# A change to a kernel

A Trainium2 kernel in raw Bass. Each change is traced through the code before it is run; then its result is given, and at the end why.

## The inputs

From the reference program:

~~~python
D_MODEL = 1024
BATCH = 1
SEQ = 1024
DEPTH = 1
HEAD_DIM = 64
ATTN_HEADS = 8
ATTN_W = ATTN_HEADS * HEAD_DIM
CONV_W = 256
MEM_HEADS = 4
MEM_W = MEM_HEADS * HEAD_DIM
MIX_W = ATTN_W + CONV_W + MEM_W
N_MEM = 256
DILATED_PATTERNS = ((128, 1), (512, 4), (2048, 16))
ROPE_THETA = 500000.0
ROT_DIM = HEAD_DIM // 4
CONV_K = 31
FFN_CONV_K = 3
D_FF = 2816
IN_COLS = 3 * ATTN_W + 2 * CONV_W + MEM_W
SPLITS = (ATTN_W, 2 * ATTN_W, 3 * ATTN_W, 3 * ATTN_W + 2 * CONV_W)
NORM_EPS = 1e-6
NEG_INF = -1e30
GRID_W = 64
CTX_LEN = 256
ROPE_THETA_2 = 10000.0
F32 = jnp.float32
A_HEADS = 4
A_QK = HEAD_DIM
A_V = 2 * HEAD_DIM
A_QBLOCK = 128
B_HEADS = 4
B_DK = HEAD_DIM // 2
B_DV = HEAD_DIM
B_GATE_RANK = 16
B_GATE_TAU = 16.0
B_CHUNK = 64
C_HEADS = 4
C_DH = HEAD_DIM
NA_ROWS = 8
NA_COLS = 16
A_WIDTH = A_HEADS * A_V
B_WIDTH = B_HEADS * B_DV
C_WIDTH = C_HEADS * C_DH
MIX_WIDTH = A_WIDTH + B_WIDTH + C_WIDTH
IN_WIDTH = sum(IN_SIZES)
N_GROUPS = 4
EXPERTS_PER_GROUP = 8
TOP_K = 2
def setup_inputs(seed=0):
    out = dict(first_inputs(seed))
    for name, value in second_inputs(seed + 1).items():
        if name != "x":
            out[name + "_2"] = value
    return out
def setup_inputs(seed=0):
    import zlib
    import numpy as np
    out = dict(_drawn_inputs(seed))
    spreads = {}
    factors = {'mix_norm_g': 5.757,
     'mem_norm_g': 8.0,
     'q_norm_g': 8.0,
     'k_norm_g': 8.0,
     'mq_norm_g': 8.0,
     'mk_norm_g': 8.0,
     'conv_dw_b': 4.134,
     'conv_ln_g': 5.199,
     'conv_ln_b': 6.263,
     'ffn_norm_g': 3.53,
     'ffn_dw_b': 3.458,
     'b_mod_2': 2.802,
     'norm1_g_2': 8.0,
     'norm2_g_2': 5.651,
     'diff_lambda_2': 4.728,
     'diff_sub_g_2': 43.133,
     'gla_w_decay_2': 3.892,
     'gla_b_decay_2': 8.0,
     'gla_norm_g_2': 8.0,
     'na_rel_bias_2': 64.0,
     'b_router_group_2': 8.0,
     'b_router_expert_2': 27.761,
     'final_g_2': 8.823}
    for name, (base, spread) in spreads.items():
        noise = np.random.default_rng([zlib.crc32(name.encode()), seed]).standard_normal(out[name].shape)
        drawn = base * np.exp(spread * noise) if base else spread * noise
        out[name] = jnp.asarray(drawn.astype(out[name].dtype))
    for name, factor in factors.items():
        out[name] = (out[name] * factor).astype(out[name].dtype)
    return out
~~~

## The kernel

This version passes the check below. Parts that the changes do not touch are left out, as marked.

~~~python
from contextlib import ExitStack
import numpy as np
import concourse.bass as bass
from concourse import mybir
F32 = mybir.dt.float32
I32 = mybir.dt.int32
U32 = mybir.dt.uint32
U8 = mybir.dt.uint8
ACT = mybir.ActivationFunctionType
ALU = mybir.AluOpType
AX = mybir.AxisListType
P = 128
T = 1024
D = 1024
KD = D // P
NMEM = 256
NCTX = 256
FF = 2816
KF = FF // P
KH = KF // 2
DQ = KH * P
BANK = 512
# ... lines 23 to 35 left out
    def sb(self, name, shape, dt=F32):
        return self.ctx.enter_context(self.nc.sbuf_tensor(f"{self.tag}_{name}", shape, dt))
    def ps(self, name, shape, dt=F32):
        return self.ctx.enter_context(self.nc.psum_tensor(f"{self.tag}_{name}", shape, dt))
    def sem(self, name):
        self.sems.append(self.nc.alloc_semaphore(f"{self.tag}_{name}"))
        return self.sems[-1]
class Steps:
    def __init__(self, eng, sem):
        self.eng, self.sem, self.n, self.i, self.k = eng, sem, 0, None, 0
# ... lines 46 to 65 left out
    def __init__(self, nc, sb, tag, w_dram, K, count, first=0):
        self.dram, self.K, self.count, self.first = w_dram, K, count, first
# ... lines 68 to 82 left out
        for dst, src, sem in self.copies:
            sp.dma_start(dst, src).then_inc(sem, 16)
def attention(nc, tag, cst, pairs, q, keys, v, KT, diff=None, scratch=None, ahead=None):
    out = q
    tiles = T // P
    I = pairs * tiles
# ... lines 89 to 195 left out
                def keep(i, g):
                    t, j = i % tiles, i * ng + g
                    if i % 4 == 0 and i // 4 >= PT and g == 0:
                        act.wait_ge(o_ready, i // 4 - PT + 1)
                    act.wait_ge(t_ready, j + 1)
                    to = groups[g]
                    cuts = [y for y in range(len(to) + 1) if y in (0, len(to)) or to[y][1] != to[y - 1][1] + 1]
                    for a, b in zip(cuts, cuts[1:]):
                        ins = nc.scalar.activation(
                            probT[i // 4 % PT][:, to[a][0], to[a][1]:to[a][1] + b - a, t % 4 * P:(t % 4 + 1) * P],
                            t_banks[j % 2][:, a * P:b * P].rearrange("p (x n) -> p x n", n=P), ACT.Copy)
                    ins.then_inc(t_free, 1)
# ... lines 208 to 229 left out
                def mix(i):
                    a = i % NP
                    if diff is None:
                        dve.wait_ge(p_ready, 2 * i + 2)
                        st.done(V.reciprocal(mixing[:, i, :], den[:, i, :]))
                        V.tensor_tensor(prob[:, a], prob[:, a], mixing[:, i, :].unsqueeze(2).broadcast_to([P, 2, NS]),
                                        ALU.mult).then_inc(d_ready, 1)
                    else:
                        dve.wait_ge(p_ready, 2 * i + 2)
                        st.done(V.reciprocal(mixing[:, i, 0:1], den[:, i, 1:2]))
                        st.done(V.scalar_tensor_tensor(out=mixing[:, i, 1:2], in0=mixing[:, i, 0:1], scalar=diff[0],
                                                       in1=den[:, i, 0:1], op0=ALU.mult, op1=ALU.mult))
                        V.scalar_tensor_tensor(out=prob[:, a, 0, :], in0=prob[:, a, 1, :], scalar=mixing[:, i, 1:2],
                                               in1=prob[:, a, 0, :], op0=ALU.mult, op1=ALU.add).then_inc(d_ready, 1)
# ... lines 244 to 260 left out
    I = pairs * tiles
# ... lines 262 to 366 left out
                def keep(i, u):
                    if i % 4 == 0 and i // 4 >= PT and u == 0:
                        act.wait_ge(o_ready, i // 4 - PT + 1)
                    act.wait_ge(t_ready, 2 * i + u + 1)
                    nc.scalar.activation(probT[:, i // 4 % PT, u, i % 4, :], t_ps[:, u, :], ACT.Copy).then_inc(t_free, 1)
# ... lines 372 to 429 left out
def near_attention(nc, din, cst, q, k, kx, v2, vn, bias, bias_in, scratch, ahead, other, other_den, gain):
    out, v = q, v2[:, :, 512:768]
    pairs, tiles = 2, T // P
    heads, NB_ = 4, bias.shape[1]
    pieces = [(m, x) for m in range(heads) for x in range(2)]
    I = pairs * tiles
# ... lines 436 to 438 left out
    with Phase(nc, "an") as ph:
# ... lines 440 to 447 left out
        rows, eps_sq = ph.sb("rows", [P, heads * TT]), ph.sb("eps_sq", [P, heads * TT])
# ... lines 449 to 451 left out
        vn_in, squared, summed, meaned, rooted, widened, spread_ready, normed = (ph.sem(x) for x in (
            "vn_in", "squared", "summed", "meaned", "rooted", "widened", "spread_ready", "normed"))
        groups = [[(0, x) for x in range(4)], [(1, x) for x in range(4)], [(0, 4), (1, 4)]]
        with nc.Block() as block:
# ... lines 456 to 473 left out
            def _(pe):
                def scores(i):
                    m, t = i // tiles, i % tiles
                    R, C = t // 4, t % 4
# ... lines 478 to 536 left out
                        mm = nc.tensor.transpose(n_ps[:, t * P:(t + 1) * P], sq[:, p, t * P:(t + 1) * P], cst["ident"])
# ... lines 538 to 564 left out
                def keep(i, g):
                    if i % 4 == 0 and i // 4 >= PT and g == 0:
                        act.wait_ge(o_ready, i // 4 - PT + 1)
                    act.wait_ge(t_ready, 3 * i + g + 1)
                    b = i // 4 % PT
                    if g < 2:
                        ins = nc.scalar.activation(probT[:, b, g, i % 4, 0:4 * P], t_ps[:, (3 * i + g) % 2, :], ACT.Copy)
                    else:
                        ins = nc.scalar.activation(probT[:, b, :, i % 4, 4 * P:5 * P],
                                                   t_ps[:, (3 * i + g) % 2, 0:2 * P].rearrange("p (u n) -> p u n", u=2), ACT.Copy)
                    ins.then_inc(t_free, 1)
# ... lines 576 to 628 left out
                def finish(p):
                    m, x = pieces[p]
                    dve.wait_ge(spread_ready, p + 1)
                    half = other[:, m, x * BANK:(x + 1) * BANK]
                    V.scalar_tensor_tensor(out=half, in0=n_ps[:], scalar=gain[:, m:m + 1], in1=half, op0=ALU.mult,
                                           op1=ALU.mult).then_inc(normed, 1)
# ... lines 635 to 660 left out
    pairs = [(4 + 2 * i, 5 + 2 * i) for i in range(5)]
    NP = len(pairs)
    order = [0, 2, 1, 3] + [c for c0, c1 in pairs for c in (c1, c0)]
# ... lines 664 to 671 left out
    half = 15
# ... lines 673 to 689 left out
        diag = spare.rearrange("p (t n) -> p t n", t=TT)
# ... lines 691 to 697 left out
        S = ph.ps("S", [P, T])
# ... lines 699 to 706 left out
        product_done, copied, added, weights_added, tokens_added = (ph.sem(x) for x in (
            "product_done", "copied", "added", "weights_added", "tokens_added"))
# ... lines 709 to 717 left out
        squared, summed, rooted, inverted, heads_ready, step = (ph.sem(s) for s in (
            "squared", "summed", "rooted", "inverted", "heads_ready", "step"))
# ... lines 720 to 1084 left out
                def keep(j):
                    kind, c = tiles[j]
                    dve.wait_ge(tile_done, tile_no(j))
                    if kind == "p":
                        V.tensor_tensor(proj[:, c, :], acc[:, j % 2, :], rstd[:], ALU.mult).then_inc(dve_kept, 1)
                    else:
                        V.tensor_tensor(km[:, c, :], acc[:, j % 2, 0:NMEM], mrstd[:], ALU.mult).then_inc(dve_kept, 1)
# ... lines 1092 to 1163 left out
                    ins = V.tensor_copy(heads[g:g + 8], cst["ident"][g:g + 8, g:g + 8].unsqueeze(2).broadcast_to([8, 8, 64]))
# ... lines 1165 to 1167 left out
                V.tensor_tensor(diag[:], cst["ident"].unsqueeze(1).broadcast_to([P, TT, P]),
                                tok[:].unsqueeze(2).broadcast_to([P, TT, P]), ALU.mult).then_inc(tok_ready, 1)
# ... lines 1170 to 1271 left out
                    V.tensor_tensor(diag[:, 0:2, :], cst["ident"].unsqueeze(1).broadcast_to([P, 2, P]),
                                    mtok[:].unsqueeze(2).broadcast_to([P, 2, P]), ALU.mult).then_inc(mtok_ready, 1)
# ... lines 1274 to 1333 left out
    W = KD * 2 * P
# ... lines 1335 to 1349 left out
        mixed = [hidden[:, 4:8, :], hidden[:, 12:16, :]]
# ... lines 1351 to 1359 left out
        diag = flat[:, 0:T].rearrange("p (t n) -> p t n", t=TT)
# ... lines 1361 to 1370 left out
        done, dve_kept, act_kept, scaled, squared, sum_added, tok_ready, tok_inverted, rstd_ready, step = (ph.sem(s) for s in (
            "done", "dve_kept", "act_kept", "scaled", "squared", "sum_added", "tok_ready", "tok_inverted", "rstd_ready", "step"))
# ... lines 1373 to 1603 left out
                V_.tensor_tensor(diag, cst["ident"].unsqueeze(1).broadcast_to([P, TT, P]),
                                 tok[:].unsqueeze(2).broadcast_to([P, TT, P]), ALU.mult).then_inc(tok_inverted, 1)
# ... lines 1606 to 1666 left out
def down_and_in(nc, din, vecs, cst, h, hidden, V, down_ready, mod, gains, lam_out, pr, pc, v2, vr, h_dram, h_back, ffn_ps):
    tag = "dn"
    a1, ac, a2, shc = gains
    neg_lam, sub_g = lam_out
    TR = TT + 2
    LOW = 7
# ... lines 1673 to 1679 left out
    pairs = [(10, 11), (0, 1), (2, 3), (4, 5), (12, 13), (14, 15), (6, 16)]
    M = len(pairs)
    order = [8, 9] + [c for pair in pairs for c in pair] + [LOW]
    rows = [(0, t) for t in range(TR)] + [(1, t) for t in (TT, TT + 1)] + [(1, t) for t in range(TT)]
    prods = [("h", 8, 1), ("h", 9, 1), ("h", 8, 0), ("h", 9, 0)]
    for m, pair in enumerate(pairs):
# ... lines 1686 to 1690 left out
    NR = 6
# ... lines 1692 to 1696 left out
    with Phase(nc, tag) as ph:
# ... lines 1698 to 1710 left out
        diag = flat[:, 0:T].rearrange("p (t n) -> p t n", t=TT)
# ... lines 1712 to 1727 left out
        down_done, added, turned_b, s14_ready, s2_ready, s3_ready = (ph.sem(s) for s in (
            "down_done", "added", "turned_b", "s14_ready", "s2_ready", "s3_ready"))
# ... lines 1730 to 1734 left out
        swapped = [ph.sem("swapped0"), ph.sem("swapped1")]
        act_kept, c_done, multiplied, summed, squared, sum_added, step = (ph.sem(s) for s in (
            "act_kept", "c_done", "multiplied", "summed", "squared", "sum_added", "step"))
# ... lines 1738 to 1763 left out
        with nc.Block() as block:
# ... lines 1765 to 2005 left out
            def _(act):
# ... lines 2007 to 2037 left out
                for u, (m, a) in enumerate(units):
                    act.wait_ge(multiplied, u + 1)
                    nc.scalar.activation(prod[:, u % 2, :], prod[:, u % 2, :], ACT.Copy,
                                         accum_out=mod[:, m:m + 1, a]).then_inc(summed, 1)
# ... lines 2042 to 2147 left out
                    V_.tensor_tensor(diag[:, 4 * x:4 * x + 4, :], cst["ident"].unsqueeze(1).broadcast_to([P, 4, P]),
                                     t.unsqueeze(2).broadcast_to([P, 4, P]), ALU.mult).then_inc(tok_inverted, 1)
# ... lines 2150 to 2283 left out
                V_.tensor_tensor(cdiag, cst["ident"].unsqueeze(1).broadcast_to([P, 2, P]),
                                 ctok[:].unsqueeze(2).broadcast_to([P, 2, P]), ALU.mult).then_inc(tok_inverted, 1)
# ... lines 2286 to 2298 left out
E_ = 32
BR = 96
GR = BR // 32
NB = 56
NBI = NB + 1
MIN_NB = -(-2 * T // BR)
ROWS = 7
GROUP, GROUPS = 9, 3
TT = T // P
# ... lines 2308 to 2314 left out
def gla_and_out(nc, tag, cst, vecs, din, h, h_dram, gate2, others, w, dec_in, wb, xb, pr, pc, rows, V):
    W = T + NCTX
    C = T // P
# ... lines 2318 to 2321 left out
    out, gate = pr[:, 6:8, :], pr[:, 15:17, :]
    b_dec, gain = vecs["b_dec"], vecs["gla_g"]
    n_out = 2 * KD
    with Phase(nc, tag) as ph:
        z, e, keep_ = (V[:, x * 2 * W:(x + 1) * 2 * W].rearrange("p (a t) -> p a t", a=2) for x in range(3))
        pairs = [V[:, x * 2 * T:(x + 1) * 2 * T].rearrange("p (a t) -> p a t", a=2) for x in range(3)]
# ... lines 2328 to 2333 left out
        S = ph.sb("S", [P, 2, C, 4 * 64])
# ... lines 2335 to 2354 left out
        u_ready, u_used, state_ready, unit_ready, kept_dve, kept_act, o_ready, o_kept = (ph.sem(s) for s in (
            "u_ready", "u_used", "state_ready", "unit_ready", "kept_dve", "kept_act", "o_ready", "o_kept"))
        part_done, part_added = ph.sem("part_done"), ph.sem("part_added")
        squared, summed, rooted, inverted, widened, spread, gated, normed = (ph.sem(s) for s in (
# ... lines 2359 to 2368 left out
        with nc.Block() as block:
# ... lines 2370 to 2455 left out
                        mm = nc.tensor.transpose(ps[:, 2 + j % 2, x * P:(x + 1) * P], src[4 * j + x], cst["ident"])
# ... lines 2457 to 2494 left out
                        mm = nc.tensor.transpose(n_spread[i][:, t * P:(t + 1) * P], wide[:, i, t * P:(t + 1) * P], cst["ident"])
# ... lines 2496 to 2498 left out
            def _(act):
# ... lines 2500 to 2520 left out
                def keep(n, units):
                    m = GLA_HALVES[n - 1]
                    for u in units:
                        act.wait_ge(unit_ready, 4 * n + u + 1)
                        kept_until(act, 4 * n + u - 4)
                        src = ring[u % 2].rearrange("p h (c t) -> p (h c) t", t=P)
                        for r in range(0, P, m):
                            to = r ^ m
                            ins = nc.scalar.activation(at_unit(u // 2, u % 2)[r:r + m, :, to:to + m],
                                                       src[r:r + m, :, to:to + m], ACT.Copy)
                        ins.then_inc(kept_act, 1)
# ... lines 2532 to 2562 left out
            def _(dve):
# ... lines 2564 to 2579 left out
                def arguments(n):
                    m = GLA_HALVES[n - 1]
                    nb = T // (2 * m)
                    half = "p (n h m) -> p n h m"
# ... lines 2584 to 2595 left out
                def keep(n, units):
                    if n in by_act:
                        return
                    mask = cst["ident"] if n == 0 else masks[:, n - 1, :]
                    mask = mask.unsqueeze(1).broadcast_to([P, 8, P])
                    for u in units:
                        dve.wait_ge(unit_ready, 4 * n + u + 1)
                        src = ring[u % 2].rearrange("p h (c t) -> p (h c) t", t=P)
                        dst = at_unit(u // 2, u % 2)
                        if n == 0:
                            ins = V_.scalar_tensor_tensor(out=dst, in0=src, scalar=2.0, in1=mask, op0=ALU.mult, op1=ALU.mult)
                        else:
                            kept_until(dve, 4 * n + u - 4)
                            ins = V_.copy_predicated(dst, mask, src)
                        ins.then_inc(kept_dve, 1)
# ... lines 2611 to 2678 left out
                for i in range(2):
                    dve.wait_ge(squared, i + 1)
                    V_.tensor_tensor(out[:, i, :], out[:, i, :], gate[:, i, :], ALU.mult).then_inc(gated, 1)
                for i in range(2):
                    r_ = n_rows[:, i].rearrange("p t y -> p (t y)")
                    dve.wait_ge(rooted, i + 1)
                    V_.reciprocal(r_, r_).then_inc(inverted, 1)
                    dve.wait_ge(inverted, i + 1)
                    V_.tensor_copy(wide[:, i, :].rearrange("p (t y n) -> p t y n", t=TT, y=2), n_rows[:, i].unsqueeze(
                        3).broadcast_to([P, TT, 2, 64])).then_inc(widened, 1)
# ... lines 2689 to 2695 left out
def route(nc, tag, cst, vecs, din, h, mixed, wb, big, V, mod, a2, r, h2_dram, wu, u_ready, xb, x_ready):
    def m(j):
        return mod[:, j * KD:(j + 1) * KD, 0]
    NR = ROWS
    n = KD
    with Phase(nc, tag) as ph:
        spread = big[:, 0, :].rearrange("p (k n) -> p k n", k=KD)
        sq, ssum = big[:, 2:4, :], big[:, 5, :]
        rows = V[:, 0:NR * T].rearrange("p (x n) -> p x n", x=NR)
# ... lines 2705 to 2713 left out
        lg, pen, le, cand, both, cumx = (carve(TT, x) for x in (36, E_, E_, E_, E_, E_))
# ... lines 2715 to 2719 left out
        std, swapped = r["std"], r["swapped"]
# ... lines 2721 to 2726 left out
        rstd, flag = ph.sb("rstd", [P, TT]), ph.sb("flag", [P, NB])
        which = ph.sb("which", [P, 2 * TT, NB])
        acc = ph.ps("acc", [P, 2, T])
# ... lines 2730 to 2735 stand in the diff
        row_stored = [ph.sem(f"row_stored{u}") for u in range(NR)]
        route_in, final_in, wa_ready, ws_ready, spread_ready, const_ready, row_made, row_kept, ids_kept = (ph.sem(s) for s in (
            "route_in", "final_in", "wa_ready", "ws_ready", "spread_ready", "const_ready", "row_made", "row_kept", "ids_kept"))
        done, half_done, added, squared, sum_added, logits_ready, logits_kept, logits_turned, summed, rooted, rstd_ready = (ph.sem(s) for s in (
            "done", "half_done", "added", "squared", "sum_added", "logits_ready", "logits_kept", "logits_turned", "summed", "rooted", "rstd_ready"))
        turned, evicted, both_ready, pre_ready, first_ready, lanes_ready, ids_ready, exp_in, exp_done, step = (
            ph.sem(s) for s in ("turned", "evicted", "both_ready", "pre_ready", "first_ready", "lanes_ready",
                                "ids_ready", "exp_in", "exp_done", "step"))
# ... lines 2744 to 2747 left out
        with nc.Block() as block:
            @block.sync
            def _(sp):
                sp.dma_start(wr[:], din["w_route"]).then_inc(route_in, 16)
                sp.dma_start(b_row[:], din["b_route"].partition_broadcast(P)).then_inc(route_in, 16)
                sp.dma_start(r["final"], din["final_row"].partition_broadcast(P)).then_inc(final_in, 16)
                for t in range(TT):
                    sp.wait_ge(evicted, t + 1)
                    sp.dma_start(h2_dram[t * P:(t + 1) * P, :], rows[:, t % NR, :]).then_inc(row_stored[t % NR], 16)
                sp.wait_ge(first_ready, 1)
                first = sp.value_load(r["first"][0:1, 0:1], min_val=0, max_val=E_ - 1)
# ... lines 2759 to 2762 left out
                sp.wait_ge(x_ready[0], 16)
# ... lines 2764 to 2769 left out
            def _(pe):
                def logits(k, x):
                    pe.wait_ge(added, k + 1 if k < n - 1 else n + x)
# ... lines 2773 to 2782 left out
                def token_sums(x):
# ... lines 2784 to 2787 left out
                    mm.then_inc(summed, 1)
# ... lines 2789 to 2794 left out
                for j in range(n):
                    if j >= 2:
                        pe.wait_ge(added, j - 1)
# ... lines 2798 to 2829 left out
                        mm = nc.tensor.transpose(acc[:, t % 2, k * P:(k + 1) * P], h[:, k, t * P:(t + 1) * P], cst["ident"])
                    mm.then_inc(turned, 1)
                pe.wait_ge(both_ready, 1)
                nc.tensor.matmul(pre_ps, cst["before"], both.rearrange("p t e -> p (t e)"), start=True, stop=False)
                nc.tensor.matmul(pre_ps, cst["ones"], cumx.rearrange("p t e -> p (t e)"), start=False, stop=True)
                nc.tensor.matmul(tot_ps, cst["ones"], total, start=True, stop=True).then_inc(pre_ready, 1)
                for x in range(2 * TT):
                    pe.wait_ge(lanes_ready, x // TT + 1)
                    mm = nc.tensor.matmul(listed_ps, which[:, x, :], lanes[:, x, 0:BR], start=(x == 0), stop=(x == 2 * TT - 1))
                mm.then_inc(listed_ready, 1)
                pe.wait_ge(evicted, TT)
                pe.wait_ge(block_made, 1)
# ... lines 2842 to 2847 stand in the diff
                    act.wait_ge(added, j + 1)
                    if j >= 3:
                        act.wait_ge(sum_added, j - 1)
                    nc.scalar.activation(ssum if j == 0 else sq[:, j % 2, :], h[:, j, :], ACT.Square).then_inc(squared, 1)
                    if j == 2:
                        act.wait_ge(row_made, 1)
                        row = S.rearrange("p c n -> p (c n)")
                        nc.scalar.activation(r["gate5"][0:BR], row[0:BR, 0:8 * BR], ACT.Copy)
# ... lines 2856 to 2861 left out
                for x in range(2):
                    s = slice(x * BANK, (x + 1) * BANK)
                    act.wait_ge(added, n + x)
                    if x == 0:
                        act.wait_ge(sum_added, n - 2)
                    nc.scalar.activation(sq[:, j % 2, s], h[:, j, s], ACT.Square).then_inc(squared, 1)
                    act.wait_ge(logits_ready, x + 1)
                    nc.scalar.activation(lgT[:, s], S[:, x, :], ACT.Copy).then_inc(logits_kept, 1)
                act.wait_ge(summed, 2)
                nc.scalar.activation(std, tok_ps, ACT.Sqrt, bias=cst["eps"], scale=1.0 / D).then_inc(rooted, 1)
                act.wait_ge(rstd_ready, 1)
                for t in range(TT):
# ... lines 2874 to 2876 left out
                    nc.scalar.activation(rows[:, t % NR, :], acc[:, t % 2, :], ACT.Copy, scale=rstd[:, t:t + 1]).then_inc(
# ... lines 2878 to 2882 left out
            def _(pool):
                nc.gpsimd.memset(xb[0:BR], 0.0).then_inc(x_cleared, 1)
# ... lines 2885 to 2888 left out
                for u in range(2):
                    pool.indirect_dma_start(xb[0:BR, u, :], None, h2_dram,
                                            bass.IndirectOffsetOnAxis(ap=r["ids"][0:BR, u:u + 1], axis=0),
                                            bounds_check=T - 1, oob_is_err=False).then_inc(x_ready[u], 16)
            @block.vector
            def _(dve):
# ... lines 2895 to 2898 left out
                def add_square(k):
                    dve.wait_ge(squared, k + 1)
# ... lines 2901 to 2916 left out
                ident = cst["ident"].unsqueeze(1).broadcast_to([P, KD, P])
                V_.memset(wa[:, :, 36:64], 0.0)
                V_.tensor_tensor(halves[:], cst["ident"][:, 0:36], cst["ident"][:, 64:100], ALU.add)
                V_.tensor_tensor(wa[:, :, 0:36], wr[:], wide(a2, 36), ALU.mult).then_inc(wa_ready, 1)
# ... lines 2921 to 2938 left out
                for x in range(2):
# ... lines 2940 to 2943 left out
                    dve.wait_ge(squared, n + x)
# ... lines 2945 to 2947 left out
                dve.wait_ge(rooted, 1)
                V_.reciprocal(rstd[:], std).then_inc(rstd_ready, 1)
# ... lines 2950 to 2958 left out
                for g in range(4):
                    last = V_.tensor_tensor(le[:, :, g * 8:g * 8 + 8], lg[:, :, 4 + g * 8:12 + g * 8],
# ... lines 2961 to 2983 left out
                V_.tensor_copy(r["first"], one_bex).then_inc(first_ready, 1)
# ... lines 2985 to 2996 left out
                    st.done(V_.tensor_tensor(here, wide(blkf[:, a], NB), cst["block"].unsqueeze(1).broadcast_to([P, TT, NB]),
                                             ALU.is_equal))
# ... lines 2999 to 3007 left out
                st.done(V_.tensor_copy(r["count"], cnt))
# ... lines 3009 to 3012 left out
                V_.tensor_copy(listed[:], listed_ps).then_inc(listed_kept, 1)
                dve.wait_ge(block_turned, 1)
                V_.tensor_copy(r["block"][0:1, :], block_ps).then_inc(block_kept, 1)
                dve.wait_ge(ids_ready, 1)
                st.done(V_.tensor_scalar(flag[0:BR], ids_ps[0:BR], -float(T), -float(T), ALU.is_ge, ALU.mult))
# ... lines 3018 to 3024 stand in the diff
    with Phase(nc, tag) as ph:
# ... lines 3026 to 3033 stand in the diff
        x_ps = ps[:, 0:2, :].rearrange("p a (k n) -> p (a k) n", n=P)
        up_ps, y_ps = ps[:, 2:4, :], ps[:, 4:6, :]
# ... lines 3036 to 3042 stand in the diff
        idx_set, turned, xT_ready, up_done, silu_done, hid_ready, h_turned, hT_ready, y_done, y_kept = (ph.sem(x) for x in (
            "idx_set", "turned", "xT_ready", "up_done", "silu_done", "hid_ready", "h_turned", "hT_ready", "y_done",
            "y_kept"))
        gates_ready, summed, scaled, added, mixed, squared, rooted, inverted, finished, step = (ph.sem(x) for x in (
            "gates_ready", "summed", "scaled", "added", "mixed", "squared", "rooted", "inverted", "finished", "step"))
        def used(eng):
            return eng.value_load(r["count"][0:1, 0:1], min_val=1, max_val=NB)
        def used_pairs(eng):
            return eng.value_load(r["count"][0:1, 1:2], min_val=1, max_val=NB // 2)
        with nc.Block() as block:
            @block.sync
            def _(sp):
# ... lines 3055 to 3075 left out
                                load_down(i, 0, i * 2)
                pairs = used_pairs(sp)
                load_down(pairs - 1, 1, pairs * 2 - 1)
# ... lines 3079 to 3088 stand in the diff
            def _(pool):
                nb = used(pool)
                pool.sem_inc(y_free, 2)
                pool.sem_inc(row_set, 1)
                def gather(i, u, nth):
                    nc.gpsimd.tensor_copy(idx[:, u:u + 1], ids[:, bass.ds(i * 2 + u, 1)]).then_inc(idx_set, 1)
                    pool.wait_ge(idx_set, nth)
                    pool.sem_inc(pool_seen, 1)
                    pool.indirect_dma_start(xb[0:BR, u, :], None, h2_dram,
# ... lines 3098 to 3113 stand in the diff
                gather(1, 1, 2)
                pool.wait_ge(turned, 4)
                gather(2, 0, 3)
                scatter(0, 0)
                with pool.Fori(2, NB // 2) as i:
# ... lines 3119 to 3136 left out
            def _(pe):
# ... lines 3138 to 3146 left out
                def turn(i, u):
                    pe.wait_ge(x_ready[u], i * 16 + 16)
                    pe.wait_ge(xT_ready, i * 2 + (u + 1))
                    for k in range(KD):
                        mm = nc.tensor.transpose(x_ps[:, k, 0:BR], xb[0:BR, u, k * P:(k + 1) * P], cst["ident"][0:BR, 0:BR])
                    mm.then_inc(turned, 1)
                def product(i, u, s, first=False):
# ... lines 3154 to 3156 left out
                    pe.wait_ge(u_ready[2 * s + u], i * 16 + 16)
# ... lines 3158 to 3171 left out
                def down(i, u):
                    pe.wait_ge(hT_ready, i * 2 + (u + 2))
                    pe.wait_ge(d_ready[u], i * 16 + 16)
                    pe.wait_ge(y_kept, i * 2 + (u + 1))
                    for c in range(2):
                        for k in range(KH):
                            def rows(g):
# ... lines 3179 to 3193 stand in the diff
                product(0, 0, 1)
                product(0, 1, 0)
# ... lines 3196 to 3215 left out
                pairs = used_pairs(pe)
                turn_hidden(pairs - 1, 1)
# ... lines 3218 to 3228 stand in the diff
                    act.sem_inc(s, n)
                def keep_x(i, u, first=False):
                    act.wait_ge(turned, i * 2 + (u + 2))
                    act.wait_ge(up_done, i * 2 + (u + 1))
                    for k in range(KD):
                        ins = nc.scalar.activation(xT[:, u, k, :], x_ps[:, k, 0:BR], ACT.Identity, bias=shift[:, k:k + 1],
                                                   scale=a2[:, k:k + 1])
                        if first:
                            ins.then_inc(first_xT, 1)
                    if first:
# ... lines 3239 to 3241 left out
                        ins.then_inc(xT_ready, 1)
                def silu(i, u):
# ... lines 3244 to 3259 stand in the diff
                        with act.Fori(0, GROUP) as j:
                            i = act.snap(o * GROUP + j + 1)
# ... lines 3262 to 3282 stand in the diff
            def _(dve):
                nb = used(dve)
                dve.sem_inc(hid_ready, 1)
                dve.sem_inc(hT_ready, 1)
                dve.sem_inc(y_kept, 1)
                def weigh():
                    st = Steps(dve, step)
                    g4, top, gate, V_ = r["g4"], r["top"], r["gate"], nc.vector
# ... lines 3291 to 3293 left out
                    st.done(V_.reciprocal(gate[:, 0], low[:]))
                    st.done(V_.tensor_tensor(gate[:, 1], gate[:, 0], top, ALU.mult))
                    st.done(V_.tensor_tensor(low[:], gate[:, 1], gate[:, 0], ALU.subtract))
                    st.done(V_.tensor_tensor(low[:], low[:], r["swapped"], ALU.mult))
# ... lines 3298 to 3304 stand in the diff
                    nc.vector.tensor_copy(hT[:], h_ps[:]).then_inc(hT_ready, 1)
                def multiply(i, u):
# ... lines 3307 to 3309 left out
                    nc.vector.tensor_tensor(hid[:, 1, :], hid[:, 0, :], up_ps[:, 1, 0:W], ALU.mult).then_inc(hid_ready, 1)
                def keep_y(i, u):
# ... lines 3312 to 3314 left out
                    nc.vector.tensor_tensor(y[:, u, 0:2 * W].rearrange(by_group, g=GR, c=2),
                                            y_ps[:, :, 0:W].rearrange("p c (g n) -> p g c n", g=GR),
                                            r["gate5"].rearrange(by_group, g=GR, c=2), ALU.mult).then_inc(y_kept, 1)
# ... lines 3318 to 3333 left out
                pairs = used_pairs(dve)
# ... lines 3335 to 3337 left out
                for t in range(PET, TT):
                    dve.wait_ge(scaled, t - PET + 1)
                    row = rows[:, t % ROWS, :]
# ... lines 3341 to 3366 stand in the diff
                return ctx.enter_context(nc.sbuf_tensor(name, shape, dt))
            diff_den = sb("diff_den", [P, 4 * TT, 2])
# ... lines 3369 to 3376 left out
def experts_block(nc, din, cst, vecs, h, h_dram, mod, a2, big, pc, vr, V, w_o2, dec_in, out, stack):
    with ExitStack() as outer:
# ... lines 3379 to 3390 stand in the diff
        u_ready = [nc.alloc_semaphore(f"{half}_ready{u}") for half in ("gate", "up") for u in range(2)]
        x_ready = [nc.alloc_semaphore("x_ready0"), nc.alloc_semaphore("x_ready1")]
        with nc.sbuf_tensor("wb", [P, KD, 2 * P], F32) as wb:
# ... lines 3394 to 3400 stand in the diff
    f = np.float32
    ident = np.eye(P, dtype=f)
# ... lines 3403 to 3405 left out
    def logs(count):
        return -np.where(count > 0, np.log(np.maximum(count, 1)), NEG).astype(f)
# ... lines 3408 to 3424 left out
    small = {"ones": np.ones((P, P), f), "ident": ident, "window64": window64, "window128": window128,
# ... lines 3426 to 3431 left out
def program(nc, din, out, upto=99):
    small, tables = constants()
    with ExitStack() as ctx:
        def sb(name, shape, dt=F32):
            return ctx.enter_context(nc.sbuf_tensor(name, shape, dt))
# ... lines 3437 to 3453 left out
        a1, ac, a2, shc = (sb(x, [P, KD]) for x in ("a1", "ac", "a2", "shc"))
        with ExitStack() as stack:
            def inner(name, shape, dt=F32):
                return stack.enter_context(nc.sbuf_tensor(name, shape, dt))
            big = inner("big", [P, KF, T])
# ... lines 3459 to 3498 left out
def lay_out(x):
# ... lines 3500 to 3506 left out
    small, tables = constants()
# ... lines 3508 to 3528 left out
def more(x, d, v, tables, col, wtiles, wrows):
# ... lines 3530 to 3546 left out
    d["gla_masks"] = np.stack([((i // (2 * m_) == j // (2 * m_)) & (i // m_ != j // m_)).astype(np.uint8) for m_ in GLA_HALVES],
                              axis=1)
# ... lines 3549 to 3561 left out
    def by_half(w, halves):
        e, rows, width = w.shape
        return np.ascontiguousarray(w.reshape(e, rows // P, P, halves, width // halves).transpose(0, 3, 2, 1, 4)).reshape(
            e, halves, P, -1)
    order = [c * BANK + g * P + i for g in range(GR) for c in range(2) for i in range(P)]
# ... lines 3567 to 3593 left out
~~~

## The check

Each version is built for the chip and then run in the instruction-level simulator with its race detector on. The run must end, and the outputs must be finite and agree with the reference within bounds. A version can fail by a data race, a semaphore race, a deadlock, NaN or inf, wrong values, a read of memory that it has not written, or a refusal by the build. The simulator fills memory that was never written with NaN and refuses most reads of bytes that still belong to an earlier tile.

## Change 1, to the kernel above

~~~diff
--- before.py
+++ after.py
@@ -2730,6 +2730,7 @@
         S = ph.ps("S", [P, 2, BANK])
         Q = ph.ps("Q", [P, BANK])
         const_ps, tot_ps, ids_ps, tok_ps, pre_ps = Q[:, 0:36], Q[:, 64:96], Q[:, 128:128 + NB], Q[:, 200:208], Q[:, 256:512]
+        third_ps = S[:, 0, 0:2 * 64].rearrange("p (g n) -> p g n", g=2)
         lt_ps = S[:, 0, 0:TT * 36].rearrange("p (t e) -> p t e", t=TT)
         lgT = ph.sb("lgT", [P, T])
         listed_ps, listed = S[0:NB, 1, 0:BR], ph.sb("listed", [NB, BR])
@@ -2842,6 +2843,9 @@
                 nc.tensor.matmul(block_ps, bex[0:NB], cst["ident"][0:NB, 0:NB], start=True, stop=True).then_inc(block_turned, 1)
                 pe.wait_ge(listed_kept, 1)
                 nc.tensor.transpose(ids_ps[0:BR], listed[:], cst["ident"][0:NB, 0:NB]).then_inc(ids_ready, 1)
+                for g in range(1, GR):
+                    mm = nc.tensor.transpose(third_ps[0:32, g - 1, 0:NB], listed[:, 32 * g:32 * g + 32], cst["ident"][0:NB, 0:NB])
+                mm.then_inc(ids_ready, 1)
             @block.scalar
             def _(act):
                 for j in range(n - 1):
@@ -3018,7 +3022,9 @@
                 V_.scalar_tensor_tensor(out=r["ids"][0:BR, 0:NB], in0=ids_ps[0:BR], scalar=2.0 * T, in1=flag[0:BR], op0=ALU.add,
                                         op1=ALU.add).then_inc(ids_kept, 1)
                 V_.tensor_scalar(r["rows"][0:BR, :], ids_ps[0:BR], 2.0 * T, None, ALU.add)
-def experts(nc, tag, cst, din, r, ids, h2_dram, y_dram, wu, u_ready, xb, x_ready, f0, f1, y, hid, a2, shift, h, rows, out):
+                dve.wait_ge(ids_ready, 2)
+                V_.tensor_scalar(r["thirds"][0:32], third_ps[0:32, :, 0:NB], 2.0 * T, None, ALU.add)
+def experts(nc, tag, cst, din, r, ids, h2_dram, tables, wu, u_ready, xb, x_ready, f0, f1, y, hid, a2, shift, h, rows, out):
     H = 512
     KH = H // P
     PET = 4
@@ -3026,8 +3032,11 @@
         ph.sems += u_ready + x_ready
         wd = ph.sb("wd", [P, 2, KH, D])
         xT = ph.sb("xT", [P, 2, KD, BR])
-        idx, row_at = ph.sb("idx", [P, 2], I32), ph.sb("row_at", [P, 2], I32)
+        idx, row_at, third_at = ph.sb("idx", [P, 2], I32), ph.sb("row_at", [P, 2], I32), ph.sb("third_at", [P, 2, 2, 1], I32)
         W = 4 * BR
+        SCATTERS = 1 + GR
+        y_wide, y_rest = tables
+        order = [t for pair in zip(range(PET), range(PET, TT)) for t in pair]
         hT = ph.sb("hT", [P, GR, P])
         ss, rms, low, pg = (ph.sb(x, [P, TT]) for x in ("ss", "rms", "low", "pg"))
         ps = ph.ps("ps", [P, 8, BANK])
@@ -3036,7 +3045,7 @@
         h_ps = ps[:, 6, 0:GR * P].rearrange("p (k n) -> p k n", n=P)
         sum_ps = [ps[:, 2 * c:2 * c + 2, :] for c in (0, 1, 3, 2)]
         d_ready = [ph.sem("d_ready0"), ph.sem("d_ready1")]
-        moved, stored = [ph.sem("moved0"), ph.sem("moved1")], [ph.sem("stored0"), ph.sem("stored1")]
+        stored = [ph.sem("stored0"), ph.sem("stored1")]
         got0, got1 = ([ph.sem(f"got{a}_{t}") for t in range(TT)] for a in range(2))
         pool_seen, row_set, y_free, out_stored = (ph.sem(x) for x in ("pool_seen", "row_set", "y_free", "out_stored"))
         gate_done, first_xT = ph.sem("gate_done"), ph.sem("first_xT")
@@ -3079,10 +3088,12 @@
                 for f, got, a in ((f0, got0, 0), (f1, got1, 1)):
                     sp.wait_ge(up_done, pairs * 2 + (a + 1))
                     sp.wait_ge(y_free, pairs * 2 + (a + 1))
-                    for t in (4, 0, 5, 1, 6, 2, 7, 3) if a == 0 else range(TT):
-                        sp.dma_start(f[:, t, :], y_dram[a * T + t * P:a * T + (t + 1) * P, :]).then_inc(got[t], 16)
-                for t in range(TT):
-                    sp.wait_ge(finished, t + 1)
+                    for t in order:
+                        tile = slice(a * T + t * P, a * T + (t + 1) * P)
+                        sp.dma_start(f[:, t, 0:2 * W], y_wide[tile, :]).then_inc(got[t], 16)
+                        sp.dma_start(f[:, t, 2 * W:D], y_rest[tile, :]).then_inc(got[t], 16)
+                for n, t in enumerate(order):
+                    sp.wait_ge(finished, n + 1)
                     sp.dma_start(out[t * P:(t + 1) * P, :], f1[:, t, :]).then_inc(out_stored, 16)
                 sp.wait_ge(out_stored, 16 * TT)
             @block.gpsimd
@@ -3098,16 +3109,21 @@
                                             bass.IndirectOffsetOnAxis(ap=idx[0:BR, u:u + 1], axis=0),
                                             bounds_check=T - 1, oob_is_err=False).then_inc(x_ready[u], 16)
                 def free(i, u):
-                    pool.wait_ge(stored[u], i * 16 + 16)
+                    pool.wait_ge(stored[u], i * (16 * SCATTERS) + 16 * SCATTERS)
                     pool.sem_inc(y_free, 1)
                 def scatter(i, u):
                     nc.gpsimd.tensor_copy(row_at[0:BR, u:u + 1], r["rows"][0:BR, bass.ds(i * 2 + u, 1)]).then_inc(row_set, 1)
-                    pool.wait_ge(row_set, i * 2 + (u + 2))
+                    nc.gpsimd.tensor_copy(third_at[0:32, u], r["thirds"][0:32, :, bass.ds(i * 2 + u, 1)]).then_inc(row_set, 1)
+                    pool.wait_ge(row_set, i * 4 + (2 * u + 3))
                     pool.sem_inc(pool_seen, 1)
-                    pool.wait_ge(moved[u], i * (16 * GR) + 16 * GR)
+                    pool.wait_ge(y_kept, i * 2 + (u + 2))
                     pool.sem_inc(pool_seen, 1)
-                    pool.indirect_dma_start(y_dram, bass.IndirectOffsetOnAxis(ap=row_at[0:BR, u:u + 1], axis=0), y[0:BR, u, :], None,
+                    pool.indirect_dma_start(y_wide, bass.IndirectOffsetOnAxis(ap=row_at[0:BR, u:u + 1], axis=0), y[0:BR, u, :], None,
                                             bounds_check=2 * T - 1, oob_is_err=False).then_inc(stored[u], 16)
+                    for g in range(GR):
+                        at = third_at[0:32, u, g - 1, :] if g else row_at[0:32, u:u + 1]
+                        pool.indirect_dma_start(y_rest, bass.IndirectOffsetOnAxis(ap=at, axis=0), y[BR:P, u, g * 2 * P:(g + 1) * 2 * P], None,
+                                                bounds_check=2 * T - 1, oob_is_err=False).then_inc(stored[u], 16)
                 pool.wait_ge(turned, 2)
                 gather(1, 0, 1)
                 pool.wait_ge(turned, 3)
@@ -3179,15 +3195,17 @@
                                 return hT[:, k, 32 * g:32 * g + 32] if k < GR else hT[:, g, BR:P]
                             mm = grouped(y_ps[:, c, :], rows, wd[:, u, k, c * BANK:(c + 1) * BANK], k == 0, k == KH - 1)
                     mm.then_inc(y_done, 1)
-                def token_sum(t):
+                def residual(t):
                     for k in range(KD):
                         nc.tensor.matmul(sum_ps[t][:, k // 4, k % 4 * P:(k % 4 + 1) * P], h[:, k, t * P:(t + 1) * P], cst["ident"],
                                          start=(k % 4 == 0), stop=False)
-                    pe.wait_ge(got0[t], 16)
+                def weighted(t, a, f, got):
+                    pe.wait_ge(got[t], 32)
                     for half in range(2):
-                        mm = nc.tensor.matmul(sum_ps[t][:, half, :], r["diag"][:, t, :], f0[:, t, half * BANK:(half + 1) * BANK],
-                                              start=False, stop=True)
-                    mm.then_inc(summed, 1)
+                        mm = nc.tensor.matmul(sum_ps[t][:, half, :], r["diag1"][t] if a else r["diag"][:, t, :],
+                                              f[:, t, half * BANK:(half + 1) * BANK], start=False, stop=(a == 1))
+                    if a:
+                        mm.then_inc(summed, 1)
                 turn(0, 0)
                 product(0, 0, 0, True)
                 turn(0, 1)
@@ -3218,11 +3236,13 @@
                 down(pairs - 1, 1)
                 pe.wait_ge(gates_ready, 1)
                 pe.wait_ge(xT_ready, pairs * 2 + 2)
-                token_sum(0)
-                token_sum(1)
-                token_sum(2)
-                pe.wait_ge(y_kept, pairs * 2 + 1)
-                token_sum(3)
+                for t in range(PET):
+                    if t == PET - 1:
+                        pe.wait_ge(y_kept, pairs * 2 + 1)
+                    residual(t)
+                    weighted(t, 0, f0, got0)
+                for t in range(PET):
+                    weighted(t, 1, f1, got1)
             @block.scalar
             def _(act):
                 for s, n in ((xT_ready, 1), (silu_done, 1)):
@@ -3244,16 +3264,11 @@
                     act.wait_ge(gate_done, i * 2 + (u + 1))
                     act.wait_ge(hid_ready, i * 2 + (u + 1))
                     nc.scalar.activation(hid[:, 0, :], up_ps[:, 0, 0:W], ACT.Silu).then_inc(silu_done, 1)
-                def move_y(i, u):
-                    act.wait_ge(y_kept, i * 2 + (u + 2))
-                    for g in range(GR):
-                        act.dma_start(y[32 * g:32 * g + 32, u, 2 * W:D], y[BR:P, u, g * 2 * P:(g + 1) * 2 * P]).then_inc(moved[u], 16)
                 keep_x(0, 0, True)
                 silu(0, 0)
                 keep_x(0, 1)
                 silu(0, 1)
                 keep_x(1, 0)
-                move_y(0, 0)
                 nb = used(act)
                 with act.Fori(0, GROUPS) as o:
                     with act.If(o * (2 * GROUP) + 2 < nb):
@@ -3262,21 +3277,22 @@
                             with act.If(i * 2 < nb):
                                 silu(i, 0)
                                 keep_x(i, 1)
-                                move_y(i - 1, 1)
                                 silu(i, 1)
                                 keep_x(i + 1, 0)
-                                move_y(i, 0)
-                pairs = used_pairs(act)
-                move_y(pairs - 1, 1)
                 act.wait_ge(gates_ready, 1)
                 for t in range(PET, TT):
-                    act.wait_ge(got0[t], 16)
+                    act.wait_ge(got0[t], 32)
                     nc.scalar.activation(f0[:, t, :], f0[:, t, :], ACT.Copy, scale=r["gate"][:, 0, t:t + 1]).then_inc(scaled, 1)
                 nc.scalar.activation(rms[:, 0:1], cst["eps"], ACT.Sqrt)
-                for t in range(TT):
-                    act.wait_ge(mixed, t + 1)
-                    nc.scalar.activation(f0[:, t, :], f1[:, t, :], ACT.Square, accum_out=ss[:, t:t + 1]).then_inc(squared, 1)
-                    act.wait_ge(squared, t + 1)
+                for n, t in enumerate(order):
+                    if t < PET:
+                        act.wait_ge(summed, t + 1)
+                        x = sum_ps[t].rearrange("p a n -> p (a n)")
+                    else:
+                        act.wait_ge(mixed, t - PET + 1)
+                        x = f1[:, t, :]
+                    nc.scalar.activation(f0[:, t, :], x, ACT.Square, accum_out=ss[:, t:t + 1]).then_inc(squared, 1)
+                    act.wait_ge(squared, n + 1)
                     nc.scalar.activation(rms[:, t:t + 1], ss[:, t:t + 1], ACT.Sqrt, bias=cst["eps"],
                                          scale=1.0 / D).then_inc(rooted, 1)
             @block.vector
@@ -3298,7 +3314,10 @@
                     st.done(V_.tensor_tensor(gate[:, 0], gate[:, 0], low[:], ALU.add))
                     st.done(V_.tensor_tensor(gate[:, 1], gate[:, 1], low[:], ALU.subtract))
                     V_.tensor_tensor(r["diag"], cst["ident"].unsqueeze(1).broadcast_to([P, PET, P]),
-                                     gate[:, 0, 0:PET].unsqueeze(2).broadcast_to([P, PET, P]), ALU.mult).then_inc(gates_ready, 1)
+                                     gate[:, 0, 0:PET].unsqueeze(2).broadcast_to([P, PET, P]), ALU.mult)
+                    for t in range(PET):
+                        ins = V_.tensor_scalar(r["diag1"][t], cst["ident"], gate[:, 1, t:t + 1], None, ALU.mult)
+                    ins.then_inc(gates_ready, 1)
                 def keep_hidden(i, u):
                     dve.wait_ge(h_turned, i * 2 + (u + 2))
                     dve.wait_ge(y_done, i * 2 + (u + 2))
@@ -3341,26 +3360,21 @@
                     nc.vector.scalar_tensor_tensor(out=row, in0=row, scalar=r["std"][:, t:t + 1], in1=f0[:, t, :], op0=ALU.mult,
                                                    op1=ALU.add).then_inc(added, 1)
                 def mix(t):
+                    dve.wait_ge(added, t - PET + 1)
+                    dve.wait_ge(got1[t], 32)
+                    nc.vector.scalar_tensor_tensor(out=f1[:, t, :], in0=f1[:, t, :], scalar=r["gate"][:, 1, t:t + 1], in1=rows[:, t % ROWS, :],
+                                                   op0=ALU.mult, op1=ALU.add).then_inc(mixed, 1)
+                def finish(n, t):
+                    dve.wait_ge(rooted, n + 1)
+                    nc.vector.reciprocal(rms[:, t:t + 1], rms[:, t:t + 1]).then_inc(inverted, 1)
+                    dve.wait_ge(inverted, n + 1)
+                    x = sum_ps[t].rearrange("p a n -> p (a n)") if t < PET else f1[:, t, :]
+                    nc.vector.scalar_tensor_tensor(out=f1[:, t, :], in0=x, scalar=rms[:, t:t + 1],
+                                                   in1=r["final"], op0=ALU.mult, op1=ALU.mult).then_inc(finished, 1)
+                for n, t in enumerate(order):
                     if t < PET:
-                        dve.wait_ge(summed, t + 1)
-                        rest = sum_ps[t].rearrange("p a n -> p (a n)")
-                    else:
-                        dve.wait_ge(added, t - PET + 1)
-                        rest = rows[:, t % ROWS, :]
-                    dve.wait_ge(got1[t], 16)
-                    nc.vector.scalar_tensor_tensor(out=f1[:, t, :], in0=f1[:, t, :], scalar=r["gate"][:, 1, t:t + 1], in1=rest,
-                                                   op0=ALU.mult, op1=ALU.add).then_inc(mixed, 1)
-                def finish(t):
-                    dve.wait_ge(rooted, t + 1)
-                    nc.vector.reciprocal(rms[:, t:t + 1], rms[:, t:t + 1]).then_inc(inverted, 1)
-                    dve.wait_ge(inverted, t + 1)
-                    nc.vector.scalar_tensor_tensor(out=f1[:, t, :], in0=f1[:, t, :], scalar=rms[:, t:t + 1],
-                                                   in1=r["final"], op0=ALU.mult, op1=ALU.mult).then_inc(finished, 1)
-                mix(0)
-                for t in range(TT):
-                    if t + 1 < TT:
-                        mix(t + 1)
-                    finish(t)
+                        mix(t + PET)
+                    finish(n, t)
 def second_block(nc, din, cst, vecs, h, mod, neg_lam, sub_g, pr, pc, v2, vr, o2_first):
     with ExitStack() as ctx:
             def sb(name, shape, dt=F32):
@@ -3379,12 +3393,14 @@
         def keep(name, shape, dt=F32):
             return outer.enter_context(nc.sbuf_tensor(name, shape, dt))
         h2_dram = nc.dram_tensor("h2_dram", (T, D), F32).ap()
-        y_dram = nc.dram_tensor("y_dram", (2 * T, D), F32).ap()
-        blk, ids, out_rows = keep("blk", [P, NB], I32), keep("ids", [P, NBI], I32), keep("out_rows", [P, NB], I32)
+        y_wide, y_rest = (nc.dram_tensor(x, (2 * T, n), F32).ap() for x, n in (("y_wide", 8 * BR), ("y_rest", D - 8 * BR)))
+        blk, ids = keep("blk", [P, NB], I32), keep("ids", [P, NBI], I32)
         count, first_expert = keep("count", [P, 3], I32), keep("first_expert", [P, 1], I32)
-        small = big[:, 20, 4 * P:4 * P + 9 * TT]
+        small = big[:, 20, 4 * P:8 * P]
         r = {"g4": small[:, 0:4 * TT].rearrange("p (t g) -> p t g", t=TT), "top": small[:, 4 * TT:5 * TT],
-             "gate": small[:, 5 * TT:7 * TT].rearrange("p (a t) -> p a t", a=2), "std": small[:, 7 * TT:8 * TT], "swapped": small[:, 8 * TT:9 * TT], "rows": out_rows[:], "block": blk[:], "count": count[:], "ids": ids[:], "first": first_expert[:],
+             "gate": small[:, 5 * TT:7 * TT].rearrange("p (a t) -> p a t", a=2), "std": small[:, 7 * TT:8 * TT], "swapped": small[:, 8 * TT:9 * TT],
+             "rows": small[:, 9 * TT:9 * TT + NB], "thirds": small[:, 9 * TT + NB:9 * TT + 3 * NB].rearrange("p (g n) -> p g n", g=2),
+             "diag1": [big[:, (18, 21)[t // 2], 8 * BR + t % 2 * P:8 * BR + (t % 2 + 1) * P] for t in range(4)], "block": blk[:], "count": count[:], "ids": ids[:], "first": first_expert[:],
              "gate5": big[:, 18, 0:8 * BR], "final": big[:, 19, :], "diag": big[:, 20, 0:4 * P].rearrange("p (t n) -> p t n", n=P)}
         wu = big[:, 0:16, :].rearrange("p a n -> p (a n)").rearrange("p (u s k n) -> p u s k n", u=2, s=2, k=KD)
         xb = keep("xb", [P, 2, D])
@@ -3394,7 +3410,7 @@
             gla_and_out(nc, "go", cst, vecs, din, h, h_dram, mod[:, 2 * KD:3 * KD, 0], cols(big[:, 8:14, :]), w_o2, dec_in, wb[:], xb,
                         big[:, 0:17, :], pc, vr, V)
             route(nc, "ro", cst, vecs, din, h, cols(big[:, 6:8, :]), wb, big, V, mod, a2, r, h2_dram, wu, u_ready, xb, x_ready)
-        experts(nc, "ex", cst, din, r, ids[:], h2_dram, y_dram, wu, u_ready, xb, x_ready, big[:, 0:8, :], big[:, 8:16, :], big[:, 16:18, :],
+        experts(nc, "ex", cst, din, r, ids[:], h2_dram, (y_wide, y_rest), wu, u_ready, xb, x_ready, big[:, 0:8, :], big[:, 8:16, :], big[:, 16:18, 0:8 * BR],
                 big[:, 21, 0:8 * BR].rearrange("p (a n) -> p a n", a=2), a2, mod[:, 3 * KD:4 * KD, 0], h,
                 V[:, 0:ROWS * T].rearrange("p (x n) -> p x n", n=T), out)
 def constants():
~~~

### Trace

1. Inventory, in diff order.
- `route`: `third_ps` views S bank 0, columns 0:128. PE adds two transposes and a second `ids_ready` increment. DVE adds a wait for 2 and writes `r["thirds"]`.
- `experts` setup: `y_dram` becomes `tables`. Added are `third_at`, `SCATTERS = 4` and `order`; `moved` goes.
- SP: two loads per tile into `got[t]`, and outputs in `order`.
- Pool: `scatter` issues four indirect DMAs on `stored[u]`, with new `row_set` counts and a wait on `y_kept`.
- PE: `residual` and `weighted`, with `diag1` and `f1` joining the PSUM sum.
- ACT: `move_y` removed, waits of 32, Square from PSUM for t < 4.
- DVE: `diag1` built, `mix` only for t ≥ 4, `finish(n, t)`.
- `experts_block`: two DRAM tables, a wider `small`, fp32 `rows`, `diag1` in the tails of rows 18 and 21, and `y` narrowed to 768 columns.

2. Are the third transposes legal? `listed[:, 32 * g:32 * g + 32]` is [56, 32] and the identity is 56 by 56. The output is [32, 56], within the 64 columns given to each g. GR = 3, so g = 1 and 2 fill `third_ps` slots 0 and 1. `listed` is written before `listed_kept`, which PE waits for first. Operands are legal.

3. Who else uses S bank 0 then? ACT's `lgT` copy, DVE's `lt_ps` read and the gate5 copy come early; PE has since waited for `both_ready`, `lanes_ready` and `evicted`. `listed_ps` is bank 1 and `ids_ps` is in Q. `block_ps` is defined in a left-out line, and DVE may still be copying it when PE reaches the new transposes. PE waits `evicted, TT` ahead of the block matmul, which fits a place in `acc`, but the printed lines do not prove it. A place in S bank 0 would collide; that stays a residual doubt.

4. `ids_ready` gives 1 after the first transpose and 2 after the last third. DVE reads `ids_ps` at 1 and `third_ps` at 2. Both increments come from PE, whose matmuls complete in program order as the Trainium skill's TensorE page says, so 2 covers both transposes.

5. Do `rows` and `thirds` fit? `small` is 512 wide. `swapped` ends at 72, `rows` at 128, `thirds` at 240. `diag` holds row 20, columns 0:512, apart from it. Where the `carve` buffers of `route` lie is left out. Values are integers up to 2048 in fp32, and Pool's copies into `row_at` and `third_at` convert to I32.

6. Does the data map as before? Old `move_y` put `y[96:128, u, g*256:(g+1)*256]` beside rows 32g to 32g+31, columns 768:1024. New scatters send that slice to `y_rest`, 256 columns wide. For g = 0 the indices are `row_at[0:32]`; for g = 1 and 2 they are the thirds of lanes 32:64 and 64:96. `y_wide` gets 96 rows of 768. Reloading into columns 0:768 and 768:1024 restores the old row. Padding 2T exceeds the bound 2T-1 and is skipped in both tables.

7. `row_set` starts at 1 and each scatter adds 2. Scatter (0,0) waits 3; (0,1) waits 5; (1,0) waits 7; middle (5,1) waits 25 = 1 + 2·12. With pairs = p, the last waits 4(p-1)+5 = 4p+1 = 1 + 2·2p. All agree. `third_at[0:32, u]` and the source slice are both [32, 2, 1].

8. Can a scatter read an unfinished `y`? `y_kept` starts at 1 by DVE. Block n brings it to n+2, and Pool's `y_kept, i * 2 + (u + 2)` is that value for n = 2i+u. The removed ACT wait had the same count. No remaining printed wait names `moved`.

9. Can `y`, `row_at` or `third_at` be reused too soon? `free` waits (i+1)·64: 64 for trip 0, 384 for trip 5, 64p last. All four DMAs count, so the full total covers every landing; the DMA page's warning concerns partial totals. Where `free` stands before the next scatter is left out, but its role is unchanged, and the new reads sit under the same semaphore.

10. Do the reloads see complete tables? SP still waits `y_free, pairs * 2 + (a + 1)`. For a = 0 that leaves the last block's increment outstanding, a count the passing code carried too. Why the final block cannot hold a row that the a = 0 reload reads lies in left-out lines; the change keeps this edge, with `stored` now covering four writes. It is not proved here. Each tile gets two DMAs, 32 in all, and PE, ACT and DVE all wait for 32.

11. Does `diag1` overwrite anything live? t = 0,1 go to row 18, columns 768:1024; t = 2,3 to row 21, same columns. gate5 and `hid` end at 768. DVE writes `diag` without an increment, then four `diag1`, and only the last increments `gates_ready`. VectorE is strict FIFO in the Trainium skill's PSUM page, and each next op waits for the pipe to drain, so the last completion covers the earlier ones. `gate[:, 1]` is settled by `st.done`.

12. PE sums: t = 0..3 use banks 0-1, 2-3, 6-7, 4-5. `residual` starts each bank at k = 0 or 4; no other `start` touches that bank afterwards. `weighted(t,0)` and `weighted(t,1)` then accumulate. For t = 3 the `y_kept` wait still precedes banks 4-5. `summed` rises once per t, after the f1 product.

13. Order 0,4,1,5,2,6,3,7. First trip: DVE `mix(4)` needs `added` 1 and `got1[4]`; `finish(0,0)` needs `rooted` 1, which ACT gives after `summed` 1. Then n = 1: ACT waits `mixed` 1, already given. Middle, n = 4, t = 2: `mix(6)` gives `mixed` 3, and `summed` 3 is PE's. Last, n = 7, t = 7: `mixed` 4 was given at n = 6. No engine waits on a later step of its own, so no cycle.

14. Bytes in the tail: ACT's Square overwrites `f0[:, t]` for t < 4 only after `summed`, behind PE's reads; for t ≥ 4 it follows `mixed`, hence `added`. DVE `finish` reads `sum_ps[t]` after `rooted`, when ACT's read has ended, so the two do not share a bank at once. It writes `f1[:, t]` after PE's read through `summed` and `rooted`. SP's `finished, n + 1` matches `order`. `rows` slots 4, 5, 6, 0 serve t = 4..7.

15. Weighing: no printed line gives a fault. The riskiest new access is the four-way scatter from `y`, closed by `pool.wait_ge(y_kept, i * 2 + (u + 2))` and the 64-count in `free`. Doubts left are the unseen place of `block_ps`, which could bring a bank race, and indirect DMAs whose indices sit on partitions 0:32 while data sits on 96:128, where the Trainium skill does not state a prohibition. The forecast is a pass.

Verdict before the run: it passes the check (chance of passing: 80 in 100).

### Result

The version passed the check. It also gave the right result on a Trainium2 chip.

## Why change 1 passed

A near version failed with a data race:

~~~text
PsumBankConflict: PSUM bank conflict (core 0): DVE READ(ro_Q) and the earlier PE WRITE(ro_Q) both use PSUM bank 6, partitions 0-31, and nothing orders them: the earlier instruction is PE instruction #4726 and engine DVE is only synchronized with PE instructions through #4724.
Prior Instruction I-12674 :  PE Matmult out=[dt.float32@ro_Q_set+320:[[512, 32], [1, 56]]] in=[dt.float32@pack_set+128:[[661, 56], [1, 56]], dt.float32@ro_listed_set+64:[[96, 56], [1, 32]]] start_tensor_calc=True stop_tensor_calc=True is_transpose=True tile_size=(64, 32) tile_position=(0, 0)  update:S[ro_ids_ready]++1
[cut]
~~~

From that version to this one:

~~~diff
--- before.py
+++ after.py
@@ -2731,5 +2731,5 @@
         Q = ph.ps("Q", [P, BANK])
         const_ps, tot_ps, ids_ps, tok_ps, pre_ps = Q[:, 0:36], Q[:, 64:96], Q[:, 128:128 + NB], Q[:, 200:208], Q[:, 256:512]
-        third_ps = Q[:, 256:256 + 2 * 64].rearrange("p (g n) -> p g n", g=2)
+        third_ps = S[:, 0, 0:2 * 64].rearrange("p (g n) -> p g n", g=2)
         lt_ps = S[:, 0, 0:TT * 36].rearrange("p (t e) -> p t e", t=TT)
         lgT = ph.sb("lgT", [P, T])
~~~

The delicate place is the moment after `ids_ready` reaches 1. DVE then reads `ids_ps`, which lies in `Q`: first for `flag`, then for `r["ids"]` and `r["rows"]`. PE goes straight on to the two added transposes, with no wait between. Nothing orders those writes against those reads, so they must lie in different banks or quadrants. The line that does this is `third_ps = S[:, 0, 0:2 * 64]`; DVE does not read it before `dve.wait_ge(ids_ready, 2)`.

The near version put `third_ps` at `Q[:, 256:256 + 2 * 64]`. Its columns miss those of `ids_ps`, but the bank is the same. The message shows it: PE #4726 writes `ro_Q` at +320 (256 + 64, so g = 2) and carries the `ro_ids_ready` increment, while DVE is synchronized only through #4724. The DVE read is not named; likely it is one of the `ids_ps` reads, and #4724 likely the first transpose.

The message states the rule for bank 6, partitions 0-31. The Trainium skill's PSUM page agrees: guard by bank and quadrant, not by address; on a chip a collision raises an error and can corrupt reads. The near version on a chip: not run.

The trace in hindsight. Step 3 came closest: it put `ids_ps` in Q and the new writes in S. It looked only for users of S bank 0, and step 4 recounted the increments. Neither set DVE's `ids_ps` reads against PE's next transposes, the real hazard.

Step 11 is false in "each next op waits for the pipe to drain": the VectorE page says an unheld op starts earlier, and that DRAIN is no data-visibility fence. Its conclusion, that the last increment covers the earlier writes, is not shown false: the race detector accepted it in this run.

The counts in steps 5, 7, 9 and 13 hold on recount. Steps 3, 5, 9 and 10 left points to unprinted lines. For this run, the pass settles the `block_ps` doubt and the early reload in the simulator; the correct chip result shows the indirect scatter working with indices and data on different partitions.

To carry over. When a PE write is added after an increment that releases a DVE read of PSUM, with no wait for that read between, check that the write's target is in another bank or quadrant than the released read, since disjoint columns do not separate them.
